# A change to a kernel

A Trainium2 kernel in raw Bass. Each change is traced through the code before it is run; then its result is given, and at the end why.

## The inputs

From the reference program:

~~~python
D_MODEL = 1024
BATCH = 1
SEQ = 256
DEPTH = 2
N_MIXERS = 2
HEAD_DIM = 64
N_HEADS = D_MODEL // HEAD_DIM
N_RWKV = (DEPTH + 1) // 2
N_MOBA = DEPTH // 2
DECAY_LORA = max(32, int(round(1.8 * D_MODEL ** 0.5 / 32)) * 32)
AAA_LORA = max(32, int(round(1.8 * D_MODEL ** 0.5 / 32)) * 32)
GATE_LORA = max(32, int(round(0.6 * D_MODEL ** 0.8 / 32)) * 32)
GN_EPS = HEAD_DIM * 1e-5
MOBA_BLOCK = 256
MOBA_TOPK = 3
Q_CHUNK = 128
ROPE_THETA = 10000.0
D_FF = -(-8 * D_MODEL // (3 * 256)) * 256
ALPHA = (2 * DEPTH) ** 0.25
BETA = (8 * DEPTH) ** -0.25
LN_EPS = 1e-5
DEPTH_2 = 1
N_MEM = 256
D_MIX = D_MODEL
ML_HEADS = 4
ML_DH = D_MIX // 2 // ML_HEADS
ML_W = ML_HEADS * ML_DH
ML_CHUNK = 64
CONV_W = 4
FX_HEADS = 8
FX_DH = (D_MIX - ML_W) // FX_HEADS
FX_W = FX_HEADS * FX_DH
Q_BLOCK = 128
X_HEADS = 4
X_DH = D_MODEL // X_HEADS
D_FF_2 = 4 * D_MODEL
EPS = 1e-6
IN_SIZES = (2 * ML_W, ML_W, ML_W, ML_HEADS, ML_HEADS, FX_W, FX_W, FX_W, FX_HEADS)
def setup_inputs(seed=0):
    out = dict(first_inputs(seed))
    for name, value in second_inputs(seed + 1).items():
        if name != "x":
            out[name + "_2"] = value
    return out
def setup_inputs(seed=0):
    import zlib
    import numpy as np
    out = dict(_drawn_inputs(seed))
    spreads = {}
    factors = {'rwkv_w1': 7.351,
     'rwkv_w2': 7.217,
     'rwkv_a0': 5.047,
     'rwkv_k_k': 7.266,
     'rwkv_k_a': 4.284,
     'rwkv_gn_g': 4.895,
     'rwkv_gn_b': 7.794,
     'ml_conv_b_2': 8.0,
     'ml_b_i_2': 64.0,
     'ml_b_f_2': 31.176,
     'fx_b_f_2': 26.648,
     'ln_x_2': 5.053,
     'ln_mem_2': 3.577}
    for name, (base, spread) in spreads.items():
        noise = np.random.default_rng([zlib.crc32(name.encode()), seed]).standard_normal(out[name].shape)
        drawn = base * np.exp(spread * noise) if base else spread * noise
        out[name] = __import__('jax').numpy.asarray(drawn.astype(out[name].dtype))
    for name, factor in factors.items():
        out[name] = (out[name] * factor).astype(out[name].dtype)
    return out
~~~

## The kernel

This version passes the check below. Parts that the changes do not touch are left out, as marked.

~~~python
from contextlib import ExitStack
import numpy as np
import concourse.bass as bass
from concourse import mybir
F32 = mybir.dt.float32
F32R = mybir.dt.float32r
ALU = mybir.AluOpType
ACT = mybir.ActivationFunctionType
AX_X = mybir.AxisListType.X
P = 128
T = 256
TT = T // P
# ... lines 13 to 30 left out
NL = 6
# ... lines 32 to 101 left out
for _name, _n in PARAMS:
    PCOL[_name] = sum(n for _, n in PARAMS[:len(PCOL)])
N_PARAMS = sum(n for _, n in PARAMS)
# ... lines 105 to 123 left out
def build(nc, d, out, upto=99):
    plan, first = weight_plan()
    n_slabs = len(plan)
    with ExitStack() as ctx:
# ... lines 128 to 131 left out
        ps = ctx.enter_context(nc.psum_tensor("ps", [P, 8, 512], F32))
# ... lines 133 to 293 left out
        proj_taken = sem("proj_taken")
# ... lines 295 to 298 left out
        inv_ready = [sem(f"inv_ready{t}") for t in range(TT)]
        inv_taken = [sem(f"inv_taken{t}") for t in range(TT)]
# ... lines 301 to 317 left out
        PAIRS = (S_BA0, S_KA0, S_BA1, S_KA1)
        BY_DVE = (S_AB,) + PAIRS
        SLOTS = 2 * (NL - 1)
        NEAR_SLOT = SLOTS - 2
        OF_LAST = (S_BK, S_G)
# ... lines 323 to 325 left out
        V_PARTS = [2 if slot in (0, 3, 5, 7, 8, 9) else 1 for slot in range(10)]
        SIDE_SLOTS = [(S_BK,), (S_BA0,), (S_KA0,), (S_YT,), (S_BA1,), (), (S_KA1,), (S_BON,), (), (S_G,)]
        LAST_SIDE_SLOTS = SIDE_SLOTS[:7] + [(S_G,), (), (S_BON,)]
        def chain_steps(g, slot):
            return [(g - 1, k) for k in CHAIN_SLOTS[slot]] if g and slot < len(CHAIN_SLOTS) else []
        def side_steps(g, slot):
            steps = [(g - 2 if k == S_YT else g - 1 if k in OF_LAST else g, k) for k in (SIDE_SLOTS, LAST_SIDE_SLOTS)[g == 3][slot]]
            return [(n, k) for n, k in steps if 0 <= n < 4]
# ... lines 334 to 340 left out
        for n, k in [(0, S_AB), (0, S_NT)] + [
                x for g in range(4) for slot in range(SLOTS) for x in side_steps(g, slot) + (
# ... lines 343 to 347 left out
        def wait_side(eng, n):
            by_dve = side_order[n][1] in BY_DVE
            count = sum((k in BY_DVE) == by_dve for _, k in side_order[:n + 1])
# ... lines 351 to 469 left out
        def _(act):
# ... lines 471 to 483 left out
            def take_proj(i):
                act.wait_ge(slab_done, i + 1)
                n, g = i // 4, i % 4
                if n == 2:
                    nc.scalar.copy(v_tm[:, :, 256 * g:256 * g + 256],
                                   ps[:, v_bank(i), :].rearrange("p (a b) -> p a b", a=2)).then_inc(proj_taken, 1)
                else:
                    dst = (r_fm, k_fm)[n]
                    nc.scalar.copy(dst[:, 4 * g:4 * g + 4, :],
                                   ps[:, i % 4, :].rearrange("p (a b) -> p a b", a=4)).then_inc(proj_taken, 1)
# ... lines 494 to 551 left out
            def squares(g):
                act.wait_ge(mixed_ready, 7)
                act.wait_ge(proj_taken, 5 + g)
# ... lines 555 to 577 left out
                    ins = nc.scalar.activation(e_neg[:, a, :], cum[:, a, :], ACT.Exp, scale=DECAY, bias=mid_minus[:, a:a + 1])
                ins.then_inc(growth_done, 1)
            def decay(g):
                for m in range(2):
                    ins = nc.scalar.activation(mid_step[:, m:m + 1], mid_plus[:, 2 * m + 1:2 * m + 2], ACT.Identity, scale=-1.0,
                                               bias=mid_plus[:, 2 * m:2 * m + 1])
                link(ins)
                nc.scalar.activation(first_decay[:, :], mid_plus[:, :], ACT.Exp)
                for m in range(2):
                    nc.scalar.activation(sdec[:, g, m:m + 1], cum[:, 2 * m, P - 1:P], ACT.Exp, scale=-DECAY,
                                         bias=mid_step[:, m:m + 1])
                for a in range(4):
                    ins = nc.scalar.activation(e_pos[:, a, :], cum[:, a, :], ACT.Exp, scale=-DECAY, bias=mid_plus[:, a:a + 1])
                ins.then_inc(exp_done, 1)
            def hi_half(i, q, signal=None):
                act.wait_ge(raw_loaded[i % RAW], 16 * (i // RAW + 1))
                act.wait_ge(slab_done, i - WS + 1)
                at = slice(1024 * q, 1024 * q + 1024)
                if i in HALVES:
                    for m in range(2):
                        ins = nc.scalar.copy(halves_placed(w_hi[:, i % WS, at], m), halves_first(w_raw[:, i % RAW, at], m))
                else:
                    ins = nc.scalar.copy(w_hi[:, i % WS, at], w_raw[:, i % RAW, at])
                if q:
                    ins.then_inc(hi_done, 1)
                elif signal:
                    ins.then_inc(signal, 1)
            def take_rates(g):
                for q, (name, dst) in enumerate((("rwkv_w0", sw), ("rwkv_a0", av))):
                    act.wait_ge(rate_ready, 2 * g + q + 1)
                    z = ps[:, RATE_BANKS[g][q], :]
                    for m in range(2):
                        ins = nc.scalar.activation(dst[:, 4 * g + 2 * m:4 * g + 2 * m + 2, :], z[:, T * m:T * m + T].rearrange(
                            "p (t c) -> p t c", t=2), ACT.Sigmoid, bias=pcol(name, 2 * g + m))
                    ins.then_inc(rate_taken, 1)
            def take_norm(g):
                act.wait_ge(norm_ready, g + 1)
                nc.scalar.activation(norm_k[:, 4 * g:4 * g + 4, :], ps[:, NORM_BANK[g], :].rearrange("p (a b) -> p a b", a=4),
                                     ACT.Sqrt).then_inc(norm_taken, 1)
            def side_step(g, k):
                z = side(g, k)
                if k == S_BON:
                    ins = nc.scalar.copy(bon[:, g, :], z[:, 0:8])
                elif k == S_BK:
                    ins = nc.scalar.copy(bk_tm[:, :, :, :].rearrange("p a b c -> p (a b c)"), z)
                elif k == S_G:
                    if g == 0:
                        act.wait_ge(lo_done, 14)
                    ins = nc.scalar.copy((g_sb if g < 3 else g_last)[:, :, :], z.rearrange("p (a b) -> p a b", a=2))
                else:
                    f = slice(0, T) if g < 3 else tok(int(k == S_YU))
                    z = z.rearrange("p (a b) -> p a b", a=2)[:, :, f]
                    if g:
                        act.wait_ge(rwkv_lo_done, g)
                    nc.scalar.copy((y_fm if g < 3 else y_last_fm)[:, :, f], z)
                    ins = nc.scalar.copy(mix_hi[:, 2 * g:2 * g + 2, f], z)
                ins.then_inc(side_act, 1)
            def chain_step(g, k):
                z = chain_bank(g, k)
                low, high = slice(0, HB), slice(HB, P)
                if k in (C_U0, C_U1):
                    ins = nc.scalar.copy(u_m[low, :], z[low, 0:256])
                elif k in (C_V0, C_V1):
                    ins = nc.scalar.copy(u_m[high, :], z[high, 0:256])
                elif k in (C_SA0, C_SA1):
                    if (g, k) == (0, C_SA0):
                        act.wait_ge(sig_lo_done, 1)
                    ins = nc.scalar.copy(sa_m[low, k == C_SA1, :], z[low, 0:256])
                elif k in (C_SB0, C_SB1):
                    ins = nc.scalar.copy(sa_m[high, k == C_SB1, :], z[high, 0:256])
                elif k == C_ST:
                    for m in range(2):
                        ins = nc.scalar.activation(state[:, m, :], z[:, HD * m:HD * m + HD], ACT.Copy,
                                                   scale=sdec[:, g, m:m + 1])
                else:
                    t = int(k == C_Y1)
                    ins = nc.scalar.copy((y_sb if g < 3 else y_last)[:, 4 * t:4 * t + 4, :], z[:, 0:256].rearrange("p (h c) -> p h c", h=4))
                ins.then_inc(chain_taken, 1)
            def take_near(g):
                n = side_at(g, S_NT)
# ... lines 658 to 664 stand in the diff
                at = slice(4 * t, 4 * t + 4)
                nc.scalar.activation(last_sd[:, at], last_var[:, at], ACT.Sqrt, bias=eps_c[:, 1:2], scale=1.0 / HD)\
                 .then_inc(ysd_ready, 1)
            def gate_high(g):
                if g:
                    act.wait_ge(side_ready, side_at(g - 1, S_G) + 1)
                act.wait_ge(gate_lora_loaded, 64 * (g + 1))
                nc.scalar.copy(g2_hi[:, :], g2)
                nc.scalar.copy(g2b_s[:, :], g2b[0:GB]).then_inc(gate_hi_done, 1)
            squares(0)
            for g in range(3):
                take_rates(g)
            act.wait_ge(lora1_mm, 2)
            nc.scalar.activation(sig_g, ps[:, 5, 0:T], ACT.Sigmoid)
            nc.scalar.activation(sig_g2, ps[0:LORA_B, 5, T:2 * T], ACT.Sigmoid).then_inc(lora1_out, 1)
            take_rates(3)
            take_norm(0)
            key_scale(0)
            growth(0)
            take_proj(5)
            decay(0)
            squares(1)
            take_proj(6)
            squares(2)
            take_norm(1)
            take_proj(7)
            take_norm(2)
            squares(3)
            take_proj(8)
            take_norm(3)
            take_near(0)
            take_proj(9)
# ... lines 697 to 711 stand in the diff
                        nc.scalar.copy(sig_hi[:, :], sig_g)
                        nc.scalar.copy(sig_b[2 * LORA_B:GB, :], sig_g2)
                        nc.scalar.copy(sig_b[0:LORA_B, :], sig_g2).then_inc(sig_hi_done, 1)
                    if g < 3:
                        if slot == 0:
                            key_scale(g + 1)
                        elif slot == 1:
                            growth(g + 1)
                        elif slot == 3:
                            decay(g + 1)
                        elif slot == NEAR_SLOT:
                            take_near(g + 1)
                    if (g, slot) == (0, 7):
                        take_proj(10)
                    elif (g, slot) == (0, 9):
                        take_proj(11)
                    if (g, slot) in HI_HALVES:
                        hi_half(*HI_HALVES[g, slot])
            side_step(3, S_BK)
            gate_high(3)
            for k in LAST_CHAIN:
                chain_step(3, k)
                if k == C_ST:
                    hi(first["rwkv_o"] + WS)
                elif k == C_U1:
                    last_deviation(0)
                elif k == C_SA1:
                    side_step(3, S_G)
                elif k == C_V1:
                    side_step(2, S_YT)
            side_step(3, S_YT)
            hi(first["rwkv_o"] + 1 + WS)
            last_deviation(1)
            side_step(3, S_YU)
            def after(i, r=0, per=0):
                hi(i + WS, r, per)
            def deviation(q, t):
                e = NORMS[q][3]
                act.wait_ge(stat_ready, STATS_BEFORE[q] + t + 1)
                nc.scalar.activation(sd[:, t:t + 1], mv[:, t, 1:2], ACT.Sqrt, bias=eps_c[:, e:e + 1]).then_inc(sd_ready, 1)
            def squares_of_all(q, t, src):
                e = NORMS[q][3]
                link(nc.scalar.activation(xn[:, t, :], src[:, t, :], ACT.Square, accum_out=square[:, t:t + 1]))
                nc.scalar.activation(sd[:, t:t + 1], square[:, t:t + 1], ACT.Sqrt, scale=1.0 / C,
                                     bias=eps_c[:, e:e + 1]).then_inc(sd_ready, 1)
            def squares_of_half(q, n):
                e = NORMS[q][3]
                act.wait_ge(stat_ready, STATS_BEFORE[q] + n + 2)
                at = slice(512 * n, 512 * n + 512)
                link(nc.scalar.activation(xn[:, 1, at], x_tm[:, 1, at], ACT.Square, accum_out=square[:, 1 + n:2 + n]))
                if n:
                    nc.scalar.activation(sd[:, 1:2], square[:, 2:3], ACT.Sqrt, scale=1.0 / C,
                                         bias=square[:, 3:4]).then_inc(sd_ready, 1)
                else:
                    link(nc.scalar.activation(square[:, 3:4], square[:, 1:2], ACT.Identity, scale=1.0 / C,
                                              bias=eps_c[:, e:e + 1]))
            def normalized(q, t, src):
                act.wait_ge(rstd_ready, 2 * q + t + 1)
                at = slice(512, C) if t else slice(0, C)
                if NORMS[q][4]:
                    ins = nc.scalar.activation(xn[:, t, at], src[:, t, at], ACT.Identity, scale=rstd[:, t:t + 1],
                                               bias=shift[:, t:t + 1])
                else:
                    ins = nc.scalar.activation(xn[:, t, at], src[:, t, at], ACT.Copy, scale=rstd[:, t:t + 1])
                ins.then_inc(xn_act if t else xn0_ready, 1)
            def to_features(q, k):
                name, g_at, b_at, e, mean = NORMS[q]
                act.wait_ge(tr_ready, KT * FM_NORMS.index(q) + 2 * (k // 2) + 2)
                if q not in BY_PARTS and q != 5:
                    return nc.scalar.activation(x_hi[:, k, :], feature_tile(q, k), ACT.Copy, scale=pcol(g_at[0], g_at[1] + k))
                if b_at:
                    return nc.scalar.activation(x_fm[:, k, :], feature_tile(q, k), ACT.Identity,
                                                scale=pcol(g_at[0], g_at[1] + k), bias=pcol(b_at[0], b_at[1] + k))
                return nc.scalar.activation(x_fm[:, k, :], feature_tile(q, k), ACT.Copy, scale=pcol(g_at[0], g_at[1] + k))
            def high_part(k, n):
                nc.scalar.copy(x_hi[:, k:k + n, :], x_fm[:, k:k + n, :]).then_inc(xhi_ready, n)
            def features(q):
                if q not in BY_PARTS:
                    for k in range(KT):
                        to_features(q, k).then_inc(xhi_ready, 1)
# ... lines 792 to 845 left out
            def ffn(name):
                s0, n, h0, per, rounds = FFN[name]
                slabs = per * (2 if name == "ff2" else 3)
                def step(j, r=0):
# ... lines 850 to 868 left out
                for j in range(FFN_PEEL):
                    step(j)
                with act.Fori(0, rounds) as r:
                    for j in range(FFN_PEEL, FFN_PEEL + per):
                        step(j, r)
                if name != "ff2":
                    load_gain("ffn", int(name[-1]), 1 + 2 * int(name[-1]))
                for j in range(FFN_PEEL + per * rounds, n + 1):
                    step(j)
# ... lines 878 to 1131 left out
        def _(dve):
# ... lines 1133 to 1275 left out
            def take_half_level(g, slot):
                n, dd = slot // 2 + 1, dd_m[g % 2]
                for t in range(TT):
                    dve.wait_ge(inv_ready[t], SLOTS * g + slot + 1)
                    if slot % 2 == 0:
                        mask = rc(f"level{n}").unsqueeze(1).unsqueeze(1).broadcast_to([P, 2, 2, HB])
                        V.tensor_tensor(by_bank(w_m[:, t]), level_banks(t, 0), mask, ALU.mult).then_inc(inv_taken[t], 1)
                    else:
                        d = by_bank(dd[:, t, 0])
                        V.tensor_tensor(d, level_banks(t, 0), d, ALU.add).then_inc(inv_taken[t], 1)
# ... lines 1286 to 1309 left out
            for g in range(4):
                for slot in range(SLOTS):
                    if slot == SLOTS - 1 and g < 3:
# ... lines 1313 to 1320 left out
                    for n, k in side_steps(g, slot):
# ... lines 1322 to 1486 left out
            def ffn(name):
                s0, n, h0, per, rounds = FFN[name]
                slabs = per * (2 if name == "ff2" else 3)
                def step(j, r=0):
# ... lines 1491 to 1517 left out
                for j in range(FFN_PEEL):
                    step(j)
                with dve.Fori(0, rounds) as r:
                    for j in range(FFN_PEEL, FFN_PEEL + per):
                        step(j, r)
                for j in range(FFN_PEEL + per * rounds, n + 1):
                    step(j)
# ... lines 1525 to 1779 left out
        def _(pe):
# ... lines 1781 to 1864 left out
            def side_step(g, k):
                n = side_at(g, k)
                z = free_side(n)
                b_t, k_t = av[:, 4 * g:4 * g + 4, :], sw[:, 4 * g:4 * g + 4, :]
                if k == S_BON:
                    pe.wait_ge(prep_ready, g + 1)
                    for t in range(TT):
                        for m in range(2):
                            last = mm(z[:, 4 * t + 2 * m:4 * t + 2 * m + 2], kk[:, 4 * g + 2 * m + t, :], rk_sel[:, 2 * g + m, :],
                                      start=True, stop=True)
                elif k == S_BK:
                    pe.wait_ge(prep_ready, g + 1)
                    for s, src in ((0, b_t), (1, k_t)):
                        for m in range(2):
                            last = nc.tensor.transpose(z[:, P * (2 * s + m):P * (2 * s + m) + P], src[:, 2 * m, :], ident)
                elif k == S_G:
                    pe.wait_ge(sig_lo_done, 1)
                    pe.wait_ge(gate_lo_done, g + 1)
                    for t in range(TT):
                        three(z[:, T * t:T * t + T], sig_hi[:, tok(t)], sig_lo[:, tok(t)], g2_hi[:, :], g2_lo[:, :], True, False)
                        last = mm(z[:, T * t:T * t + T], sig_b[:, tok(t)], g2b_s[:, :], start=False, stop=True)
                elif k in PAIRS:
                    t, src = int(k in (S_BA1, S_KA1)), b_t if k in (S_BA0, S_BA1) else k_t
                    both = (z, free_side(n + 1))
                    c0 = HB if k in (S_BA0, S_BA1) else 0
                    for m in range(2):
                        for q in range(2):
                            f = slice(HD * q, HD * q + HD)
                            last = mm(both[q][:, T * m + c0:T * m + T], src[f, 2 * m + t, :],
                                      ar[f, 2 * g + m, t, :, :].rearrange("p s c -> p (s c)")[:, c0:T], start=True, stop=True)
                            if m and q == 0:
                                last.then_inc(side_ready, 1)
                else:
                    pe.wait_ge(y_ready, g + 1 + (k == S_YU))
                    y2 = (y_sb if g < 3 else y_last)[:, :, :].rearrange("p (t h) c -> p t (h c)", t=TT)
                    for m in range(2):
                        for t in range(TT) if g < 3 else (int(k == S_YU),):
                            last = nc.tensor.transpose(z[:, T * m + P * t:T * m + P * t + P], y2[:, t, P * m:P * m + P], ident)
                last.then_inc(side_ready, 1)
# ... lines 1904 to 1938 left out
            def from_state(g, part, z):
                for s, h in enumerate(HEADS):
# ... lines 1941 to 1943 left out
                    for f in (halves_of(0), halves_of(1)):
                        last = mm(z[f, HD * h:HD * h + HD], ar[q, 2 * g + m, 1, part, f], state[q, m, :], start=s == 0, stop=False)
                return last
            def chain_step(g, k):
# ... lines 1948 to 1960 left out
                                      stop=f.start == 0 and s == 3)
                elif k in (C_SA0, C_SA1, C_SB0, C_SB1):
                    half = halves_of(int(k in (C_SB0, C_SB1)))
                    pe.wait_ge(chain_taken, chain_at(g, k))
                    pe.wait_ge(inv_taken[t], SLOTS * (g + 1))
                    for s, h in enumerate(HEADS):
                        last = mm(z[half, HD * h:HD * h + HD], dd[half, t, 0, s, :], u_m[half, HD * h:HD * h + HD],
                                  start=True, stop=True)
                elif k in (C_V0, C_V1):
                    pe.wait_ge(chain_taken, chain_at(g, k))
                    for s, h in enumerate(HEADS):
                        last = mm(z[HB:P, HD * h:HD * h + HD], off_g[:, t, s, :], sa_m[0:HB, t, HD * h:HD * h + HD],
                                  start=False, stop=s == 3)
                elif k == C_ST:
                    pe.wait_ge(chain_taken, chain_at(g, k))
                    for h in range(4):
                        q, m = head(h)
                        o = z[q, HD * m:HD * m + HD]
                        mm(o, bk_tm[:, 0, m, q], sa_m[:, 0, HD * h:HD * h + HD], start=True, stop=False)
                        last = mm(o, bk_tm[:, 1, m, q], v(0, h), start=False, stop=True)
                else:
                    t = int(k == C_Y1)
                    if t:
                        last = from_state(g, 1, z)
                        fence(last)
                    for s, h in enumerate(HEADS):
                        for f in both:
                            last = mm(z[f, HD * h:HD * h + HD], akrk_g[:, t, s, 1, f], v(t, h), start=not t and s == 0, stop=False)
                    pe.wait_ge(chain_taken, chain_at(g, (C_SB0, C_SB1)[t]) + 1)
                    for s, h in enumerate(HEADS):
                        for f in both:
                            at = slice(HD * h, HD * h + HD)
                            last = mm(z[f, at], rb_g[:, t, s, f], sa_m[:, t, at], start=False, stop=s == 3)
                last.then_inc(chain_ready, 1)
            pe.wait_ge(mix_lo_done, 3)
            for i in range(4, 8):
                pe.wait_ge(proj_taken, i - 3)
                if i == 6:
                    pe.wait_ge(rate_taken, 8)
                wide_fm(i, rx_hi, rx_lo, i % 4)
                if i == 4:
                    pe.wait_ge(lora1_out, 1)
                    pe.wait_ge(lora2_loaded, 32)
                    pe.wait_ge(consts_loaded, 32)
                    decay_and_rate(0)
                    pe.wait_ge(proj_taken, 4)
                    decay_and_rate(1)
                    pe.wait_ge(proj_taken, 5)
                    decay_and_rate(2)
                    pe.wait_ge(mixed_ready, 7)
                    pe.wait_ge(gate1_loaded, 16)
                    for lo_c, hi_c, at in ((0, P, 0), (P, GLORA, T)):
                        for k in range(KT):
                            last = mm(ps[0:hi_c - lo_c, 5, at:at + T], g1[:, k, lo_c:hi_c], mixed[:, 1, k, :],
                                      start=k == 0, stop=k == KT - 1)
                    last.then_inc(lora1_mm, 1)
                    pe.wait_ge(rate_taken, 2)
                    key_norm(0)
                    pe.wait_ge(rate_taken, 4)
                    decay_and_rate(3)
                elif i == 7:
                    key_norm(1)
                    key_norm(2)
            pe.wait_ge(mix_lo_done, 4)
            pe.wait_ge(proj_taken, 7)
            wide_tm(8, mix_hi, mix_lo, v_bank(8))
            pe.wait_ge(lora1_out, 2)
            key_norm(3)
            pe.wait_ge(norm_taken, 2)
            near_scores(0)
            pe.wait_ge(proj_taken, 8)
            wide_tm(9, mix_hi, mix_lo, v_bank(9))
            pe.wait_ge(norm_taken, 4)
            pe.wait_ge(proj_taken, 10)
            def v_part(n):
                i, t, k = 10 + n // (TT * KT), n // KT % TT, n % KT
                if t == 0 and k == 0:
                    wait_slab(pe, i)
                wh, wl = wview(w_hi, i, "wide"), wview(w_lo, i, "wide")
                last = three(ps[:, v_bank(i), T * t:T * t + T], mix_hi[:, k, tok(t)], mix_lo[:, k, tok(t)], wh[:, k, :], wl[:, k, :],
# ... lines 2041 to 2046 stand in the diff
                    links = chain_steps(g, slot)
                    for t in range(TT):
                        if slot == 0:
                            pe.wait_ge(near_taken[t], g + 1)
                            wait_side(pe, side_at(g, S_NT))
                            if g:
                                pe.wait_ge(inv_taken[t], SLOTS * g)
                        else:
                            pe.wait_ge(inv_taken[t], SLOTS * g + slot)
                        if slot % 2:
                            pe.wait_ge(turned_taken[t], (NL - 1) * g + n)
                        blocks = [(h, f, halves_of(f), halves_of(f if h < 2 else 1 - f)) for j in range(2) for h in (j, j + 2)
                                  for f in range(2)]
                        level = lambda h, rows, at: ps[rows, 2 + 2 * t + h // 2, 2 * HB * at + HB * (h % 2):2 * HB * at + HB * (h % 2) + HB]
                        if slot % 2 == 0:
                            for h, f, here, there in blocks:
                                mm(level(h, there, 0), nt_m[here, t, h], dd[here, t, 0, h], start=True, stop=True)
                            for h, f, here, there in blocks:
                                last = mm(level(h, there, 1), dd[here, t, 0, h], ident[here, here], start=True, stop=True)
                        else:
# ... lines 2067 to 2083 stand in the diff
                wait_slab(pe, first["rwkv_o"] + i)
                wh, wl = wview(w_hi, first["rwkv_o"] + i, "tall"), wview(w_lo, first["rwkv_o"] + i, "tall")
                f, c = tok(t), slice(512 * n, 512 * n + 512)
                for k in range(2):
                    last = three(ps[:, 2 + 2 * t + n, :], mix_hi[:, 2 * i + k, f], mix_lo[:, 2 * i + k, f], wh[:, k, c], wl[:, k, c],
                                 i == 0 and k == 0, i == 3 and k == 1)
                if t and n:
                    last.then_inc(slab_done, 1)
                elif i == 3:
                    last.then_inc(bank_done, 1)
            units = [(i, t, n) for i in range(3) for t in range(TT) for n in range(2)]
            side_step(3, S_BK)
            chain_step(3, C_U0)
            for t in range(TT):
                pe.wait_ge(inv_taken[t], SLOTS * 4)
            pe.wait_ge(rwkv_lo_done, 2)
            for k, unit in zip((C_SA0, C_V0, C_SB0, C_ST, C_Y0, C_U1, C_SA1), units):
                out_unit(*unit)
                chain_step(3, k)
            side_step(3, S_G)
            out_unit(*units[7])
            chain_step(3, C_V1)
            side_step(2, S_YT)
            chain_step(3, C_SB1)
            warm(free_side(side_at(3, S_YT)), 7)
            pe.wait_ge(rwkv_lo_done, 3)
            out_unit(*units[8])
            chain_step(3, C_Y1)
            side_step(3, S_YT)
            for unit in units[9:]:
                out_unit(*unit)
            for t in range(TT):
                if t:
                    side_step(3, S_YU)
                    warm(ps[:, side_bank(side_at(3, S_YT)), :], 4)
                pe.wait_ge(rwkv_lo_done, 4 + t)
                for n in range(2):
                    out_unit(3, t, n)
            def transposed(q, t, ks):
                n, src = FM_NORMS.index(q), x_tm if q in (6, 7) else xn
                for k in ks:
                    if t == 0 and k == 0:
                        pe.wait_ge(xn0_ready, n + 1)
                    if t and k == 0:
                        pe.wait_ge(xn_dve, n + 1)
                    if t and k == 4:
                        pe.wait_ge(xn_act, n + 1)
                    at = T * (k % 2) + P * t
                    last = nc.tensor.transpose(ps[:, feature_bank(q, k), at:at + P], src[:, t, P * k:P * k + P], ident)
                    if t:
                        last.then_inc(tr_ready, 1)
            def transposes(q, waits=((0, 0), (0, 0), (0, 0))):
                for t in range(TT):
                    warm(ps[:, waits[t][0], :], waits[t][1])
                    transposed(q, t, range(KT))
                warm(ps[:, waits[2][0], :], waits[2][1])
            def last_two(a, b, hi_a, lo_a, hi_b, lo_b, b_ready, q=None):
                wait_slab(pe, a)
                for n in range(2):
                    tall_unit(a, hi_a, lo_a, False, False, 0, n)
                pe.wait_ge(*b_ready)
                wait_slab(pe, b)
                for n in range(2):
                    tall_unit(b, hi_b, lo_b, False, True, 0, n)
                for n in range(2):
                    tall_unit(a, hi_a, lo_a, False, False, 1, n)
                    if q and n:
                        transposed(q, 0, range(KT))
                        transposed(q, 1, range(4))
                    tall_unit(b, hi_b, lo_b, False, True, 1, n)
            def ffn(name, q):
                s0, n, h0, per, rounds = FFN[name]
                slabs = per * (2 if name == "ff2" else 3)
                def step(j, r=0):
                    up, down = ffn_slabs(name, j)
                    if j < n:
                        if h0 + j >= 2:
                            pe.wait_ge(ffn_taken, h0 + j - 1 + r * per)
                        for m, i in enumerate(up):
                            if j == 0 and m == 0:
# ... lines 2164 to 2175 left out
                for j in range(FFN_PEEL):
                    step(j)
                with pe.Fori(0, rounds) as r:
                    for j in range(FFN_PEEL, FFN_PEEL + per):
                        step(j, r)
                for j in range(FFN_PEEL + per * rounds, n + 1):
                    step(j)
# ... lines 2183 to 2499 left out
~~~

## The check

Each version is built for the chip and then run in the instruction-level simulator with its race detector on. The run must end, and the outputs must be finite and agree with the reference within bounds. A version can fail by a data race, a semaphore race, a deadlock, NaN or inf, wrong values, a read of memory that it has not written, or a refusal by the build. The simulator fills memory that was never written with NaN and refuses most reads of bytes that still belong to an earlier tile.

## Change 1, to the kernel above

~~~diff
--- before.py
+++ after.py
@@ -658,7 +658,7 @@
                 act.wait_ge(side_ready, n + 1)
                 nc.scalar.copy(nt_m[:, :, :, :].rearrange("p t h c -> p (t h c)"), ps[:, side_bank(n), :]).then_inc(side_act, 1)
             def take_turned(g, slot, t):
-                act.wait_ge(inv_taken[t], SLOTS * g + slot + 1)
+                act.wait_ge(inv_ready[t], SLOTS * g + slot + 1)
                 nc.scalar.copy(by_bank(dd_m[g % 2][:, t, 1]), level_banks(t, 1)).then_inc(turned_taken[t], 1)
             def last_deviation(t):
                 act.wait_ge(yvar_ready, 4 + t)
@@ -697,15 +697,16 @@
             for g in range(4):
                 for slot in range(SLOTS):
                     steps = chain_steps(g, slot)
-                    for t in range(TT):
-                        if slot % 2 == 0:
+                    if slot % 2 == 0:
+                        for t in range(TT):
                             take_turned(g, slot, t)
-                        if t:
-                            for n, k in side_steps(g, slot):
-                                if k not in BY_DVE:
-                                    side_step(n, k)
-                        for n, k in steps[t:t + 1]:
-                            chain_step(n, k)
+                    for n, k in steps[0:1]:
+                        chain_step(n, k)
+                    for n, k in side_steps(g, slot):
+                        if k not in BY_DVE:
+                            side_step(n, k)
+                    for n, k in steps[1:2]:
+                        chain_step(n, k)
                     if g and slot == 5:
                         gate_high(g - 1)
                     elif slot == 5:
@@ -2041,6 +2042,10 @@
                              k == 0, k == KT - 1)
                 if t and k == KT - 1:
                     last.then_inc(slab_done, 1)
+            def value_parts(slot, t):
+                n0 = 2 * sum(V_PARTS[:slot]) + t * V_PARTS[slot]
+                for part in range(n0, n0 + V_PARTS[slot]):
+                    v_part(part)
             for g in range(4):
                 for slot in range(SLOTS):
                     n, dd = slot // 2 + 1, dd_m[g % 2]
@@ -2067,17 +2072,18 @@
                             for h, f, here, there in blocks:
                                 last = mm(level(h, here, 0), dd[there, t, 1, h], w_m[there, t, h], start=True, stop=True)
                         last.then_inc(inv_ready[t], 1)
-                        if (g, slot, t) == (1, 0, 0):
-                            pe.wait_ge(proj_taken, 12)
-                        if t:
-                            for m, k in side_steps(g, slot):
-                                side_step(m, k)
-                        for step in links[t:t + 1]:
-                            chain_step(*step)
-                        if g == 0:
-                            n0 = 2 * sum(V_PARTS[:slot]) + t * V_PARTS[slot]
-                            for part in range(n0, n0 + V_PARTS[slot]):
-                                v_part(part)
+                        if g == 0 and t == 0:
+                            value_parts(slot, 0)
+                    if (g, slot) == (1, 0):
+                        pe.wait_ge(proj_taken, 12)
+                    for step in links[0:1]:
+                        chain_step(*step)
+                    for m, k in side_steps(g, slot):
+                        side_step(m, k)
+                    for step in links[1:2]:
+                        chain_step(*step)
+                    if g == 0:
+                        value_parts(slot, 1)
                     if slot == NEAR_SLOT and g < 3:
                         near_scores(g + 1)
             def out_unit(i, t, n):
~~~

### Trace

1. The diff, hunk by hunk.
- Hunk 1, ScalarE `take_turned`: the wait moves from `inv_taken[t]` to `inv_ready[t]`, same count `SLOTS * g + slot + 1`. The copy reads `level_banks(t, 1)` in PSUM, writes `dd_m[g % 2][:, t, 1]`, increments `turned_taken[t]`.
- Hunk 2, ScalarE slot loop: both `take_turned` calls come first, then chain step 0, side steps, chain step 1. Touches the order of `chain_taken`, `side_act`, `turned_taken`.
- Hunk 3, TensorE: new helper `value_parts(slot, t)`, the old `n0` formula, calling `v_part`.
- Hunk 4, TensorE slot loop: the `proj_taken` 12 wait and chain step 0 move behind the level for t=1; the side steps, chain step 1 and the t=1 value parts stay behind both levels, and in group 0 the t=0 value parts stay between the two levels.

2. Counts. `NL = 6`, so `SLOTS = 10`. TensorE does `last.then_inc(inv_ready[t], 1)` once per (g, slot, t). VectorE waits `dve.wait_ge(inv_ready[t], SLOTS * g + slot + 1)` and increments `inv_taken[t]` once per slot. Both semaphores therefore run 1..40 in step. ScalarE's new wait is 1 at (0,0), 15 at (1,4), 39 at (3,8); each is met by one increment from one engine, so the count itself is reachable and unambiguous.

3. Which bytes do the two readers take? `level = lambda h, rows, at: ps[rows, 2 + 2 * t + h // 2, 2 * HB * at + HB * (h % 2): ...]`. With `low, high = slice(0, HB), slice(HB, P)`, HB is 64 if the halves are equal; its definition is left out. For t=0 the banks are 2 (h=0,1) and 3 (h=2,3); for t=1 banks 4 and 5. The bank index does not contain `at`: at=0 is columns 0..127, at=1 columns 128..255 of the same banks. On even slots TensorE writes `level(h, there, 0)` and then `level(h, there, 1)`, with `there` covering both halves, so all 128 partitions. VectorE reads `level_banks(t, 0)` and ScalarE reads `level_banks(t, 1)`. The body of `level_banks` is left out, but the data that each reader needs lies where `level` puts it: the same two banks, the same four quadrants, different columns.

4. Is ScalarE's data complete under the new wait? The increment sits on `last`, the final at=1 matmul, and the Trainium skill, "PSUM — Partial Sum Buffer", states that matmuls start and complete in program order. `inv_ready[t]` at 1 thus covers all sixteen matmuls of (0,0,t). The read after write from TensorE is ordered.

5. Is ScalarE's read still kept apart from VectorE's read? Before the change the chain was: TensorE increments `inv_ready[t]`, VectorE's `tensor_tensor(by_bank(w_m[:, t]), level_banks(t, 0), mask, ALU.mult)` finishes and increments `inv_taken[t]`, and only then ScalarE copies. After the change both engines are released by the same value. At (g,slot,t) = (0,0,0): `inv_ready[0]` becomes 1, VectorE starts reading banks 2 and 3 columns 0..127, ScalarE starts reading banks 2 and 3 columns 128..255. ScalarE's preceding instruction is `take_proj(9)`, which waits on `slab_done` 10, a TensorE event before the loop; it carries no news of VectorE's level read. VectorE for its part has no printed wait on `turned_taken` in `take_half_level`. No semaphore orders the pair in either direction. The same PSUM page of the Trainium skill warns that two different engines on one bank and quadrant collide, a ScalarE read with a VectorE read included and at disjoint columns too, with an error and wrong data for the readers. This is a PSUM bank conflict.

6. Other trips. (0,0,1): ScalarE waits `inv_ready[1]` at 1 directly after its t=0 copy, with banks 4 and 5; again nothing from VectorE's t=1 read. (1,4,0): value 15, banks 2 and 3. (3,8,1): value 39, banks 4 and 5. Earlier ScalarE waits cannot cover it at (0,0), since `chain_steps(0, slot)` is empty and nothing stands before the two copies in that slot. The unordered pair recurs on five even slots, four groups and two tiles.

7. The SBUF write of the copy: can `dd_m[g % 2][:, t, 1]` be overwritten while still read? Its reader is the odd-slot matmul `mm(level(h, here, 0), dd[there, t, 1, h], w_m[there, t, h])`. The copy at slot 2 waits `inv_ready[t]` at 3, which follows the slot 1 matmuls (value 2) in completion order. VectorE touches `dd[:, t, 0]` only in the printed lines. That closes on the new wait itself.

8. Does TensorE overwrite the banks early? Odd slots wait `inv_taken[t]` at `SLOTS * g + slot` and `turned_taken[t]` at `(NL - 1) * g + n`; at (0,1) these are 1 and 1, at (3,9) 39 and 20, matching five copies per group over four groups. Both readers are done before the next write into banks 2..5.

9. Deadlock from the reordering? TensorE per slot: level t=0, level t=1, chain 0, side steps, chain 1. ScalarE per slot: turned t=0, turned t=1, chain 0, side steps, chain 1. The orders agree. Level t=1 now precedes chain 0; it needs `inv_taken[1]` and `turned_taken[1]` of the previous slot, which ScalarE gives at the head of that previous slot. Chain steps keep their relative order and so do side steps, so `chain_ready`, `chain_taken`, `side_ready` and `side_act` count as before; chain 0 preceded the side steps in the old order as well. The waits at the head of ScalarE's `chain_step` and `side_step` and VectorE's order in lines 1313 to 1320 are left out. No cycle shows in the printed lines.

10. `proj_taken` 12. The wait moves from after level (1,0,0) to after level (1,0,1), still ahead of `links[0:1]`. ScalarE issues `take_proj(11)` at the end of (0,9), before `take_turned(1, 0, 0)`; it waits `slab_done` 12, given by the last `v_part`, which `value_parts(9, 1)` issues before group 1. Reachable. The level (1,0,1) now ahead of the wait writes banks 4 and 5; whether `v_bank(11)` is one of them is left out, though these banks carry levels throughout group 0 while the slab accumulates.

11. Value parts. `V_PARTS` = [2,1,1,2,1,2,1,2,2,2], sum 16, so 32 parts. Slot 0: t=0 parts 0,1; t=1 parts 2,3. Slot 4: n0 = 12, then 13. Slot 9: n0 = 28, parts 28,29, then 30,31. The parts stay ascending, so the accumulation flags on `k` and the `slab_done` increments keep their sequence. The loop variable `n` for `turned_taken` is not shadowed, as the side loop uses `m, k`.

12. Weighing. The reordering of hunks 2 to 4 keeps every counter's sequence and shows no cycle. The one fault is step 5: ScalarE's copy from `level_banks(t, 1)` and VectorE's `tensor_tensor` from `level_banks(t, 0)` lose their only ordering and share banks and quadrants. The missing order holds on every schedule and is first met at g=0, slot 0, t=0 on banks 2 and 3. Wrong values would only follow from it. The forecast is a data race in the form of a PSUM bank conflict.

Verdict before the run: it fails with a data race (chance of passing: 10 in 100).

### Result

The version failed with a data race.

~~~text
PsumBankConflict: PSUM bank conflict (core 0): Activation READ(ps) and the earlier DVE READ(ps) both use PSUM bank 2, partitions 0-31, and nothing orders them: the earlier instruction is DVE instruction #103 and engine Activation is only synchronized with DVE instructions through #95.
Prior Instruction I-2293 : DVE TensorTensor wait:S[inv_ready0]>=1 out=[dt.float32@w_m_set:[[512, 128], [1, 256]]] in=[dt.float32@ps_set+1024:[[4096, 128], [512, 2], [1, 128]], dt.float32@rw_c_set+448:[[1346, 128], [0, 2], [0, 2], [1, 64]]] op=AluOpType.mult  update:S[inv_taken0]++1
Current Instruction I-405 : ACT TensorCopy wait:S[inv_ready0]>=1 out=[dt.float32@dd_a_set+256:[[1024, 128], [1, 256]]] in=[dt.float32@ps_set+1152:[[4096, 128], [512, 2], [1, 128]]]  update:S[turned_taken0]++1
~~~

## Trying a fix

Step 5 found it: `inv_ready0` at 1 releases DVE I-2293 (instruction #103) and Activation I-405 on bank 2, partitions 0-31, while Activation is synchronized only through DVE #95. Restoring `inv_taken[t]` in `take_turned` supplies the missing order for every even slot and both tiles.

~~~diff
--- before.py
+++ after.py
@@ -659,5 +659,5 @@
                 nc.scalar.copy(nt_m[:, :, :, :].rearrange("p t h c -> p (t h c)"), ps[:, side_bank(n), :]).then_inc(side_act, 1)
             def take_turned(g, slot, t):
-                act.wait_ge(inv_ready[t], SLOTS * g + slot + 1)
+                act.wait_ge(inv_taken[t], SLOTS * g + slot + 1)
                 nc.scalar.copy(by_bank(dd_m[g % 2][:, t, 1]), level_banks(t, 1)).then_inc(turned_taken[t], 1)
             def last_deviation(t):
~~~

The same count on `inv_taken[t]` follows the DVE read, so the two reads are ordered; the grouped issue order stays. VectorE takes both tiles in `take_half_level`, so no cycle shows. The remaining risk is the reordering: `inv_ready[1]` now precedes chain step 0, and a left-out VectorE line may have relied on the old order. A pass is more likely. Chance of passing: 77 in 100.

The patched version passed the check.

The run confirms that the patch cures the conflict, with hunks 2 to 4 kept; the patched version was not run on a chip. It gives up hunk 1, and with it the freedom of ScalarE's copy to run beside VectorE's read. Making VectorE's even slots wait on `turned_taken[t]` would also order the reads, untried. Hunks 2 to 4 passed together; the forecast's worry over a VectorE line guessed at left-out code.

## Why change 1 failed

The deciding rule comes from the Trainium skill, "PSUM — Partial Sum Buffer": two engines may not access one bank and quadrant at once, even for two reads at disjoint columns. By that page an overlap on a chip raises `PSUM_COLLISION`, status 1004, and colliding readers mostly get wrong data (not run on a chip). Before the change VectorE's increment on completion of its `tensor_tensor` held ScalarE's copy back.

The trace in hindsight. Step 5 decided it. Step 3 rested on left-out lines, `HB` and `level_banks`; the message settles both for t=0, with the mask's `[1, 64]` and offsets 1024 and 1152, 128 columns in each of two banks. The message shows only the trip (0,0,0); the other trips of step 6 were not reached. Step 9 misstates a source: VectorE, not ScalarE, gives `inv_taken[1]`, and only odd slots wait on `turned_taken[1]`. Steps 9 and 10 rested on left-out waits and `v_bank`. The patched version ran the reordered ScalarE and TensorE loops to the end, which bears out step 9's absence of a cycle and step 10's moved wait under the `inv_taken` wait. No second fault showed.

To carry over. When a PSUM reader's wait is moved from another reader's completion semaphore to the producer's, compute the bank and quadrant of both reads: if ScalarE and VectorE share them, even at disjoint columns, one must still be ordered after the other's completion, directly or through other waits. The rule covers their writes and TensorE's as well.
